# A change to a kernel

A Trainium2 kernel in Tile. Each change is traced through the code before it is run; then its result is given, and at the end why.

## The inputs

From the reference program:

~~~python
D_MODEL = 2048
BATCH = 1
SEQ = 256
DEPTH = 2
HEAD_DIM = 64
ATTN_WIDTH = D_MODEL // 2
ATTN_HEADS = ATTN_WIDTH // HEAD_DIM
DILATED_BRANCHES = ((128, 1), (512, 4), (2048, 16))
ATTN_BLOCK = 128
SSD_WIDTH = D_MODEL // 2
SSD_HEAD_DIM = 64
SSD_HEADS = SSD_WIDTH // SSD_HEAD_DIM
SSD_GROUPS = 2
SSD_STATE = 128
SSD_CONV = 4
SSD_CHUNK = 128
CONV_CH = SSD_WIDTH + 2 * SSD_GROUPS * SSD_STATE
MIX_WIDTH = ATTN_WIDTH + SSD_WIDTH
IN_PROJ = 3 * ATTN_WIDTH + SSD_WIDTH + CONV_CH + SSD_HEADS
D_FF = 4 * D_MODEL
NORM_EPS = 1e-5
kernel_name = "hybrid_ssd_dilated_alibi_block"
_drawn_inputs = setup_inputs
def setup_inputs(seed: int = 0) -> dict:
    key = jax.random.key(seed)
    ks = jax.random.split(key, 16)
    f32 = jnp.float32
    dt0 = jnp.exp(jax.random.uniform(ks[5], (DEPTH, SSD_HEADS), f32,
                                     minval=float(np.log(1e-3)), maxval=float(np.log(1e-1))))
    return {
        "x": jax.random.normal(ks[0], (BATCH, SEQ, D_MODEL), f32),
        "ln1_g": 1.0 + 0.02 * jax.random.normal(ks[1], (DEPTH, D_MODEL), f32),
        "w_in": jax.random.normal(ks[2], (DEPTH, D_MODEL, IN_PROJ), f32) * D_MODEL ** -0.5,
        "conv_w": jax.random.normal(ks[3], (DEPTH, SSD_CONV, CONV_CH), f32) * SSD_CONV ** -0.5,
        "conv_b": 0.02 * jax.random.normal(ks[4], (DEPTH, CONV_CH), f32),
        "dt_bias": dt0 + jnp.log(-jnp.expm1(-dt0)),
        "a_log": jnp.log(jax.random.uniform(ks[6], (DEPTH, SSD_HEADS), f32, minval=1.0, maxval=16.0)),
        "d_skip": 1.0 + 0.1 * jax.random.normal(ks[7], (DEPTH, SSD_HEADS), f32),
        "attn_norm_g": 1.0 + 0.02 * jax.random.normal(ks[8], (DEPTH, ATTN_WIDTH), f32),
        "ssd_norm_g": 1.0 + 0.02 * jax.random.normal(ks[9], (DEPTH, SSD_WIDTH), f32),
        "w_out": jax.random.normal(ks[10], (DEPTH, MIX_WIDTH, D_MODEL), f32) * MIX_WIDTH ** -0.5,
        "ln2_g": 1.0 + 0.02 * jax.random.normal(ks[11], (DEPTH, D_MODEL), f32),
        "w_mlp_in": jax.random.normal(ks[12], (DEPTH, D_MODEL, D_FF), f32) * D_MODEL ** -0.5,
        "w_mlp_out": jax.random.normal(ks[13], (DEPTH, D_FF, D_MODEL), f32) * D_FF ** -0.5,
        "final_norm_g": 1.0 + 0.02 * jax.random.normal(ks[14], (D_MODEL,), f32),
    }
def setup_inputs(seed=0):
    import zlib
    import numpy as np
    out = dict(_drawn_inputs(seed))
    spreads = {}
    factors = {'conv_b': 3.077,
     'attn_norm_g': 4.138,
     'ssd_norm_g': 4.199,
     'ln2_g': 2.817,
     'final_norm_g': 2.784}
    for name, (base, spread) in spreads.items():
        noise = np.random.default_rng([zlib.crc32(name.encode()), seed]).standard_normal(out[name].shape)
        drawn = base * np.exp(spread * noise) if base else spread * noise
        out[name] = __import__('jax').numpy.asarray(drawn.astype(out[name].dtype))
    for name, factor in factors.items():
        out[name] = (out[name] * factor).astype(out[name].dtype)
    return out
~~~

## The kernel

This version passes the check below. Parts that the changes do not touch are left out, as marked.

~~~python
import heapq
from contextlib import ExitStack
import numpy as np
import concourse.bass as bass
import concourse.tile as tile
from concourse import mybir
from concourse._compat import with_exitstack
F32 = mybir.dt.float32
F32R = mybir.dt.float32r
BF16 = mybir.dt.bfloat16
AF = mybir.ActivationFunctionType
ALU = mybir.AluOpType
AX = mybir.AxisListType
P = 128
D = 2048
T = 256
DEPTH = 2
NK = D // P
AW = 1024
HEADS = 16
HD = 64
D_FF = 8192
GF = 1024
NG = D_FF // GF
C_Q, C_K, C_V, C_Z, C_XS, C_BC, C_DT = 0, 1024, 2048, 3072, 4096, 5120, 5632
EPS = 1e-5
NEG = -1e30
SLOPES = [float(np.float32(2.0 ** (-8.0 * (h + 1) / HEADS))) for h in range(HEADS)]
K_ID, K_TRI, K_DIST, K_LNC, K_SEL, K_MASK, K_END = 0, 128, 256, 640, 1024, 1040, 1296
V_G1, V_G2, V_GA, V_GS, V_DS, V_CW, V_CB, V_AL, V_DB, V_END = 0, 32, 64, 80, 96, 112, 208, 232, 264, 296
def shape_constants():
    c = np.zeros((P, K_END), np.float32)
    i = np.arange(P)[:, None]
    j = np.arange(P)[None, :]
    c[:, K_ID:K_ID + P] = i == j
    c[:, K_TRI:K_TRI + P] = i <= j
    c[:, K_MASK:K_MASK + P] = np.where(j < i, NEG, 0.0)
    c[:, K_MASK + P:K_MASK + 2 * P] = np.where(j < i, NEG, 0.0)
    delta = np.concatenate([i - j, P + i - np.arange(2 * P)[None, :]], axis=1)
    count = (delta <= 128).astype(int) + (delta % 4 == 0) + (delta % 16 == 0)
# ... lines 41 to 49 stand in the diff
        self.panel, self.half, self.mm, self.post = panel, half, mm, post
class Panel:
    def __init__(self, src, shape):
        self.src, self.shape = src, shape
        self.raw = None
@with_exitstack
def trunk_kernel(ctx: ExitStack, tc, x_in, w_in, w_dt, w_out, w1, w2, final_g, par_in, cst_in, out):
    nc = tc.nc
    LA = 4
    const = ctx.enter_context(tc.tile_pool(name="const", bufs=1))
    xp = ctx.enter_context(tc.tile_pool(name="xp", bufs=1))
    hp = ctx.enter_context(tc.tile_pool(name="hp", bufs=2))
    rawp = ctx.enter_context(tc.tile_pool(name="rawp", bufs=3))
# ... lines 63 to 69 stand in the diff
    sp = ctx.enter_context(tc.tile_pool(name="sp", bufs=2))
    accp = ctx.enter_context(tc.tile_pool(name="accp", bufs=4, space=bass.MemoryType.PSUM))
    sap = ctx.enter_context(tc.tile_pool(name="sap", bufs=2, space=bass.MemoryType.PSUM))
    sbp = ctx.enter_context(tc.tile_pool(name="sbp", bufs=2, space=bass.MemoryType.PSUM))
    uid = [0]
    def nm(s):
        uid[0] += 1
        return f"{s}_{uid[0]}"
    def k1(s="t1", w=T):
        return k1p.tile([P, w], F32, tag="k1", name=nm(s))
    def k2(s="t2"):
        return k2p.tile([P, 512], F32, tag="k2", name=nm(s))
# ... lines 82 to 87 left out
    def small(w, s="s"):
        return sp.tile([P, w], F32, tag=f"s_{s}", name=nm(s))
    def once(w, s):
        return sp.tile([P, w], F32, tag=f"s_{s}", name=nm(s), bufs=1)
    def split(*parts):
        for hi, lo, src, g in parts:
            if g is None:
                nc.scalar.copy(hi, src)
            else:
                nc.scalar.activation(hi, src, AF.Copy, scale=g)
        for hi, lo, src, g in parts:
            if g is None:
                nc.vector.tensor_tensor(lo, src, hi.bitcast(F32), op=ALU.subtract)
            else:
                nc.vector.scalar_tensor_tensor(lo, src, g, hi.bitcast(F32), op0=ALU.mult, op1=ALU.subtract)
    mm = nc.tensor.matmul
    cst = const.tile([P, K_MASK], F32, name="cst")
    x_sb = xp.tile([P, 2, D], F32, name="x_sb")
    x_view = x_in.rearrange("b (t p) d -> p (b t) d", p=P)
    ident = cst[:, K_ID:K_ID + P]
    tri = cst[:, K_TRI:K_TRI + P]
    par = const.tile([P, V_END], F32, name="par")
    a_bc = const.tile([P, DEPTH, HEADS], F32, name="a_bc")
    ones = const.tile([P, P], F32, name="ones")
    nhalf = const.tile([P, 2], F32, name="nhalf")
    identbf = const.tile([P, P], BF16, name="identbf")
    maskbf = const.tile([P, T], BF16, name="maskbf")
    sel = const.tile([32, HEADS], F32R, name="sel")
    mask = k2("mask")[:, 0:T]
    def load_x(c):
        nc.sync.dma_start(x_sb[:, :, c * 512:(c + 1) * 512], x_view[:, :, c * 512:(c + 1) * 512])
# ... lines 119 to 124 stand in the diff
        nc.vector.tensor_copy(sel, cst[0:32, K_SEL:K_SEL + HEADS])
        nc.scalar.activation(a_bc.rearrange("p l h -> p (l h)"), par[:, V_AL:V_AL + DEPTH * HEADS], AF.Exp)
        nc.vector.tensor_scalar(a_bc, a_bc, -1.0, 0.0, op0=ALU.mult, op1=ALU.add)
    def col(base):
        return par[:, base:base + 1]
    def g1(l, k):
        return col(V_G1 + l * 16 + k)
    def g2(l, k):
        return col(V_G2 + l * 16 + k)
# ... lines 134 to 148 left out
    def spawn(task, delay=1):
        order[0] += 1
        heapq.heappush(tasks, (now[0] + delay, order[0], task))
# ... lines 152 to 158 left out
    def stages(*fs):
        def g():
            for f in fs:
                f()
                yield 1
        spawn(g())
    steps = []
    def whole_and_low(ps, wh, wl, r, k):
        if k < NK - 1:
            mm(ps, wh, r, start=(k == 0), stop=False)
            mm(ps[:, 0:T], wl, r[:, 0:T], start=False, stop=False)
        else:
            mm(ps[:, 0:T], wl, r[:, 0:T], start=False, stop=False)
            mm(ps, wh, r, start=False, stop=True)
    def w_units(units, hT):
        def unit_steps(u):
            st = {}
            panels = [Panel(u["src"](kh), [P, 8, T]) for kh in range(2)]
            def mk(kq):
                def f(hi, lo):
                    if kq == 0:
                        st["ps"] = [acc(), acc()]
                    hv = hi.rearrange("p (k c) -> p k c", k=4)
                    lv = lo.rearrange("p (k c) -> p k c", k=4)
                    h = hT()
                    for ti in range(2):
                        ps = st["ps"][ti]
                        cs = slice(ti * P, (ti + 1) * P)
                        for kk in range(4):
                            k = kq * 4 + kk
                            r = h[k // 8][:, k % 8, :]
                            whole_and_low(ps, hv[:, kk, cs], lv[:, kk, cs], r, k)
                return f
            def post():
                for ti in range(2):
                    u["post"](ti, st["ps"][ti])
            return [Step(panels[kq // 2], kq % 2, mk(kq), post if kq == 3 else None) for kq in range(4)]
        for a in range(0, len(units), 2):
            ss = [unit_steps(u) for u in units[a:a + 2]]
            if a == 0 and len(ss) == 2:
                steps.extend(ss[0][:2] + ss[1][:2] + ss[0][2:] + ss[1][2:])
# ... lines 200 to 229 stand in the diff
        return [hp.tile([P, 8, 512], F32R, tag="h", name=nm("h")) for _ in range(2)]
    def new_m():
        return hp.tile([P, 8, 512], F32R, tag="m", name=nm("m"))
    class Norm:
        def __init__(self, hT=None, g=None):
            self.hT, self.g = hT, g
            self.part = small(8, "ssp").rearrange("p (t c) -> p t c", t=2)
            self.r = None
        def chunk(self, c):
            for t in range(2):
                sq = k2("sq")
                nc.scalar.activation(sq, x_sb[:, t, c * 512:(c + 1) * 512], AF.Square,
                                     accum_out=self.part[:, t, c:c + 1])
        def transposes(self, c):
            for b in range(2):
                ps = sa() if b == 0 else sb()
                for kk in range(2):
                    k = 4 * c + 2 * b + kk
                    for t in range(2):
                        nc.tensor.transpose(ps[:, kk * T + t * P:kk * T + (t + 1) * P],
                                            x_sb[:, t, k * P:(k + 1) * P], ident)
                parts = []
                for kk in range(2):
                    k = 4 * c + 2 * b + kk
                    h = self.hT[k // 8][:, k % 8, :]
                    parts.append((h[:, 0:T], h[:, T:2 * T], ps[:, kk * T:(kk + 1) * T], self.g(k)))
                split(*parts)
        def rstd(self):
            ss = small(2, "ss")
            nc.vector.reduce_sum(ss, self.part, axis=AX.X)
            self.r = finish_rstd(ss, D)
    def finish_rstd(ss, n):
        ms = small(2, "ms")
        nc.vector.tensor_scalar(ms, ss, 1.0 / n, EPS, op0=ALU.mult, op1=ALU.add)
        r = sp.tile([P, 2], F32, tag="rstd", name=nm("rstd"), bufs=6)
        nc.gpsimd.tensor_tensor(r, ms, nhalf, op=ALU.pow)
        return r
    def chunk_task(norm, c):
        norm.chunk(c)
        yield 1
        norm.transposes(c)
    def layer(l, S, S_next):
        def rstdB_task():
            S["norm1"].rstd()
            yield 2
            ps = sb()
            r = S["norm1"].r
            for t in range(2):
                mm(ps[:, t * P:(t + 1) * P], r[:, t:t + 1].to_broadcast([P, P]), ident, start=True, stop=True)
            rb = big.tile([P, T], F32, tag="rstdB", name=nm("rstdB"))
            nc.scalar.copy(rb, ps[:, 0:T])
            S["rb"] = rb
        S["rstdB_task"] = rstdB_task
        def hT1():
            return S["hT1"]
        def joined(ps, n=P, scale=None):
            p2, u = k1("p2"), k1("u")
            if scale is None:
                nc.scalar.copy(p2[:n], ps[:n, T:2 * T])
                nc.vector.tensor_tensor(u[:n], ps[:n, 0:T], p2[:n], op=ALU.add)
            else:
                nc.scalar.mul(p2[:n], ps[:n, T:2 * T], scale)
                nc.vector.scalar_tensor_tensor(u[:n], ps[:n, 0:T], scale, p2[:n], op0=ALU.mult, op1=ALU.add)
            return u
        xs_t, bc_t = {}, {}
        def conv_post(ti, j, ps):
            st = {}
            def scaled():
                st["ub"] = ub = ubp.tile([P, T + 4], F32, tag="ub", name=nm("ub"))
                nc.gpsimd.memset(ub[:, 0:4], 0.0)
                nc.gpsimd.tensor_tensor(ub[:, 4:T + 4], st["u"], S["rb"], op=ALU.mult)
            def last_tap():
                st["a"] = k1("cv")
                nc.scalar.activation(st["a"], st["ub"][:, 4:T + 4], AF.Identity, scale=cw(l, 3, j), bias=cb(l, j))
# ... lines 304 to 308 left out
            def silu():
                if j < 8:
                    if "xs" not in xs_t:
                        xs_t["xs"] = big.tile([P, 8, T], F32, tag="xs", name=nm("xs"))
                    dst = xs_t["xs"][:, j, :]
                else:
                    if "bc" not in bc_t:
                        bc_t["bc"] = big.tile([P, 4, T], F32, tag="bc", name=nm("bc"))
                    dst = bc_t["bc"][:, j - 8, :]
# ... lines 318 to 321 left out
        for u in range(2):
            units.append(dict(src=lambda kh, u=u: kview(w_in, l, kh * 1024, C_BC + u * T, 8, T),
                              post=lambda ti, ps, u=u: conv_post(ti, 8 + 2 * u + ti, ps)))
        for u in range(4):
            units.append(dict(src=lambda kh, u=u: kview(w_in, l, kh * 1024, C_XS + u * T, 8, T),
                              post=lambda ti, ps, u=u: conv_post(ti, 2 * u + ti, ps)))
        sz = {}
        def z_post(j, ps):
# ... lines 330 to 334 left out
                nc.gpsimd.tensor_tensor(v, u, S["rb"], op=ALU.mult)
            def silu():
                nc.scalar.activation(sz["t"][:, j, :], v, AF.Silu)
            stages(scaled, silu)
        for u in range(4):
            units.append(dict(src=lambda kh, u=u: kview(w_in, l, kh * 1024, C_Z + u * T, 8, T),
                              post=lambda ti, ps, u=u: z_post(2 * u + ti, ps)))
        w_units(units, hT1)
        dts = {}
        def dt_mm(hi, lo):
# ... lines 345 to 358 stand in the diff
            if "v" not in vt:
                vt["v"] = big.tile([P, 2, AW], F32, tag="v", name=nm("v"))
            for t in range(2):
                nc.scalar.activation(vt["v"][:, t, c * 512:(c + 1) * 512], ps[t], AF.Copy,
                                     scale=S["norm1"].r[:, t:t + 1])
        for c in range(2):
            x_group(lambda i, c=c: kview(w_in, l, i * 512, C_V + c * 512, 4, 512), NK,
                    lambda k: hT1()[k // 8][:, k % 8, :], lambda ps, c=c: v_post(c, ps))
        ssd = {}
# ... lines 368 to 374 stand in the diff
            xd = once(W, "xd")
            nc.vector.tensor_tensor(s3(xd), s3(ps[:, 0:W]), dtb(l), op=ALU.add)
            yield 1
            e = once(W, "e")
            nc.scalar.activation(e, xd, AF.Abs)
            nc.scalar.activation(e, e, AF.Exp, scale=-1.0)
            yield 1
# ... lines 382 to 389 left out
            nc.vector.tensor_scalar(p, z2, 1.0 / 17.0, 0.0, op0=ALU.mult, op1=ALU.add)
            for n in (15, 13, 11, 9, 7, 5, 3):
                nc.vector.scalar_tensor_tensor(p, p, 1.0 / n, z2, op0=ALU.add, op1=ALU.mult)
            nc.vector.scalar_tensor_tensor(p, p, 1.0, zz, op0=ALU.add, op1=ALU.mult)
            rx = once(W, "rx")
            nc.vector.tensor_scalar(rx, xd, 0.0, 1.0, op0=ALU.max, op1=ALU.mult)
            dt = sp.tile([P, W], F32, tag="dt", name=nm("dt"))
            nc.vector.scalar_tensor_tensor(dt, p, 2.0, rx, op0=ALU.mult, op1=ALU.add)
# ... lines 398 to 404 stand in the diff
            cum = small(W, "cum")
            nc.vector.tensor_copy(cum, ps[:, 0:W])
            ncum = sp.tile([P, W], F32, tag="ncum", name=nm("ncum"))
            nc.vector.tensor_scalar(ncum, cum, -1.0, 0.0, op0=ALU.mult, op1=ALU.add)
            ssd["ncum"] = ncum
            dd = small(HEADS, "dd")
            nc.vector.tensor_tensor(dd, ps[:, W:W + HEADS], cum[:, 0:HEADS], op=ALU.subtract)
            nc.scalar.activation(dd, dd, AF.Exp)
# ... lines 413 to 415 left out
            cs = sp.tile([P, 2, 32], F32, tag="cs", name=nm("cs"), bufs=1)
# ... lines 417 to 423 left out
            cumT = sp.tile([32, 3 * P], F32R, tag="cumT", name=nm("cumT"), bufs=1)
            nc.scalar.copy(cumT[:, 0:T], ps[0:32, 0:T])
            nc.scalar.copy(cumT[:, T:3 * P], ps[0:32, P:T])
            ssd["cumT"] = cumT
            for g in range(2):
                nc.tensor.transpose(ps[:, T + g * P:T + (g + 1) * P], bc[:, g, 0:P], ident)
            bn = big.tile([P, 2, P], F32, tag="bn", name=nm("bn"))
            nc.vector.tensor_copy(bn.rearrange("p g n -> p (g n)"), ps[:, T:2 * T])
            ps = sa()
            for g in range(2):
                for c in range(2):
                    mm(ps[:, (g * 2 + c) * P:(g * 2 + c + 1) * P], bc[:, g, c * P:(c + 1) * P],
                       bc[:, 2 + g, c * P:(c + 1) * P], start=True, stop=True)
            cbs = big.tile([P, 2, T], F32, tag="cbs", name=nm("cbs"))
# ... lines 438 to 444 stand in the diff
            ssd["bn"] = bn
            for g in range(2):
                spawn(ssd_group(g), 1 + 12 * g)
                for i in range(4):
                    spawn(ssd_pair(4 * g + i), 4 + 12 * g + 2 * i)
        def ssd_group(g):
            xs, dt, dtd = xs_t["xs"], ssd["dt"], ssd["dtd"]
            X = big.tile([P, 2, 512], F32, tag="X", name=nm("X"))
            XD = k2("XD")
            ssd["X"].append(X)
            for c in range(2):
                ps = sa()
                for jj in range(4):
                    nc.tensor.transpose(ps[:, jj * P:(jj + 1) * P], xs[:, g * 4 + jj, c * P:(c + 1) * P], ident)
                pv = ps.rearrange("p (h d) -> p h d", h=8)
                h0 = c * HEADS + g * 8
                nc.vector.tensor_tensor(X[:, c, :].rearrange("p (h d) -> p h d", h=8), pv,
                                        dt[:, h0:h0 + 8].unsqueeze(2).to_broadcast([P, 8, HD]), op=ALU.mult)
                if c == 0:
                    nc.vector.tensor_tensor(XD.rearrange("p (h d) -> p h d", h=8), pv,
                                            dtd[:, g * 8:g * 8 + 8].unsqueeze(2).to_broadcast([P, 8, HD]), op=ALU.mult)
                yield 1
            ps = sa()
            mm(ps, ssd["bn"][:, g, :], XD, start=True, stop=True)
            S0 = big.tile([P, 512], F32, tag="S0", name=nm("S0"))
            nc.scalar.copy(S0, ps)
            ssd["S0"].append(S0)
        def ssd_pair(j):
            g = j // 4
            cumT, ncum = ssd["cumT"], ssd["ncum"]
            MT = k2("MT").rearrange("p (h t) -> p h t", h=2)
            CE = k1("CE").rearrange("p (h t) -> p h t", h=2)
            for i in range(2):
                h = 2 * j + i
                ps = sa()
                mm(ps[:, 0:3 * P], sel[:, h:h + 1].to_broadcast([32, P]), cumT, start=True, stop=False)
                mm(ps[:, 0:T], identbf, maskbf, start=False, stop=True)
                E = k1("E")
                for c in range(2):
                    nc.scalar.activation(E[:, c * P:(c + 1) * P], ps[:, c * P:(c + 1) * P], AF.Exp,
                                         bias=ncum[:, c * HEADS + h:c * HEADS + h + 1])
                ec = k1("ec", P)
                nc.scalar.activation(ec, ps[:, T:3 * P], AF.Exp)
                def weigh(i=i, E=E, ec=ec):
                    nc.vector.tensor_tensor(MT[:, i, :], E, ssd["cbs"][:, g, :], op=ALU.mult)
                    nc.gpsimd.tensor_tensor(CE[:, i, :], ec, bc_t["bc"][:, 2 + g, P:T], op=ALU.mult)
                stages(weigh)
# ... lines 492 to 503 stand in the diff
            nc.vector.tensor_tensor(y2, y, sz["t"][:, j, :], op=ALU.mult)
# ... lines 505 to 521 stand in the diff
                mm(ps[:, t:t + 1], ssq[:, t * P:(t + 1) * P], ones[:, 0:1], start=True, stop=True)
            return finish_rstd(ps[:, 0:2], n)
        att = {}
# ... lines 525 to 531 stand in the diff
            att["qk", j, which] = q
            def scaled():
                nc.gpsimd.tensor_tensor(q, u, S["rb"], op=ALU.mult)
            stages(scaled)
            if which == 1:
                t0 = 2 + 4 * (j % 2)
                spawn(att_head(j, 0), t0)
                spawn(att_head(j, 1), t0 + 1)
                spawn(att_pair(j), t0 + 5)
        def att_head(j, i):
# ... lines 542 to 548 left out
            nc.vector.scalar_tensor_tensor(s, cst[:, K_DIST:K_DIST + 3 * P], SLOPES[h], ps[:, 0:3 * P],
                                           op0=ALU.mult, op1=ALU.add)
            nc.vector.tensor_tensor(s, s, cst[:, K_LNC:K_LNC + 3 * P], op=ALU.add)
            nmx, den = small(2, "nmx"), small(2, "dn")
            nc.vector.reduce_max(nmx[:, 0:1], s[:, 0:P], axis=AX.X, negate=True)
            nc.vector.reduce_max(nmx[:, 1:2], s[:, P:3 * P], axis=AX.X, negate=True)
            yield 1
            nc.scalar.activation(s[:, 0:P], s[:, 0:P], AF.Exp, bias=nmx[:, 0:1], accum_out=den[:, 0:1])
            nc.scalar.activation(s[:, P:3 * P], s[:, P:3 * P], AF.Exp, bias=nmx[:, 1:2], accum_out=den[:, 1:2])
# ... lines 558 to 565 stand in the diff
                nc.tensor.transpose(ps[:, b * P:(b + 1) * P], s[:, b * P:(b + 1) * P], ident)
            pt = k2("pt")[:, 0:3 * P]
            if i == 0:
                nc.scalar.copy(pt, ps[:, 0:3 * P])
            else:
                nc.vector.tensor_copy(pt, ps[:, 0:3 * P])
            att["pt", h] = pt
# ... lines 573 to 590 stand in the diff
        for j in range(0, 8, 2):
            for which in range(2):
                w_units([dict(src=lambda kh, c=(C_Q, C_K)[which] + j * P: kview(w_in, l, kh * 1024, c, 8, T),
                              post=lambda ti, ps, w=which, j=j: qk_post(w, j + ti, ps))], hT1)
        def out_post(c, which, ps):
            r = S["r_att"] if which == 2 else S["r_ssd"][which]
            for t in range(2):
                xc = x_sb[:, t, c * 512:(c + 1) * 512]
# ... lines 599 to 606 left out
        def r2_task():
            S["norm2"].rstd()
            r2 = sp.tile([P, 2], F32, tag="r2", name=nm("r2"))
# ... lines 610 to 621 left out
        acts = {}
        def mlp1_post(G, f, ps):
            if f == 0:
                acts[G] = new_m()
            u = joined(ps)
            a = k1("a")
            nc.vector.scalar_tensor_tensor(a, u, 0.0, u, op0=ALU.max, op1=ALU.mult)
            m = acts[G][:, f, :]
            split((m[:, 0:T], m[:, T:2 * T], a, None))
        def mlp1(G):
# ... lines 632 to 672 stand in the diff
    states = [dict() for _ in range(DEPTH)]
    for l in range(DEPTH):
        layer(l, states[l], states[l + 1] if l + 1 < DEPTH else None)
    panels = []
    for s in steps:
        if not panels or panels[-1] is not s.panel:
            if s.panel not in panels[-4:]:
# ... lines 680 to 682 left out
    def load_to(n):
        while loaded[0] < min(n + 1, len(panels)):
            p = panels[loaded[0]]
            w = int(np.prod(p.shape[1:]))
            raw = rawp.tile([P, 2048], F32, tag="raw", name=nm("raw"))
            v = raw[:, 0:w]
# ... lines 689 to 696 stand in the diff
            p.width = w
            loaded[0] += 1
    def convert(s):
# ... lines 700 to 718 stand in the diff
            n0.transposes(h)
# ... lines 720 to 725 stand in the diff
                nxt = steps[i + LA]
                load_to(index[id(nxt.panel)])
                convert(nxt)
                load_to(index[id(nxt.panel)] + 2)
            s.mm(s.hi, s.lo)
            if s.post is not None:
                s.post()
# ... lines 733 to 749 stand in the diff
    from concourse.bass_utils import run_bass_kernel_spmd
    a = {n: np.ascontiguousarray(v) for n, v in inputs.items()}
    w_dt = a["w_in"][:, :, C_DT:].reshape(DEPTH, NK, P, HEADS).transpose(0, 2, 1, 3)
    def channels(v):
        return v.reshape(-1, P).T
    def everywhere(v):
        return np.broadcast_to(v.reshape(1, -1), (P, v.size))
# ... lines 757 to 767 left out
    for name, v in send.items():
        v = np.ascontiguousarray(v)
        arrays[f"in_{name}"] = v
        args.append(nc.dram_tensor(f"in_{name}", v.shape, mybir.dt.from_np(v.dtype), kind="ExternalInput").ap())
    args.append(nc.dram_tensor("out_dram", _OUT, F32, kind="ExternalOutput").ap())
# ... lines 773 to 776 left out
~~~

## The check

Each version is built for the chip and then run in the instruction-level simulator with its race detector on. The run must end, and the outputs must be finite and agree with the reference within bounds. A version can fail by a data race, a semaphore race, a deadlock, NaN or inf, wrong values, a read of memory that it has not written, or a refusal by the build. The simulator fills memory that was never written with NaN and refuses most reads of bytes that still belong to an earlier tile. Tile gives a tile its slot at its first write; tiles of one tag take their slots in the order in which the code first writes them, while other ready work may be reordered; a deadlock over slots is found when the kernel is built. The race detector takes semaphore waits and drains, with what follows from them, as order. Queue order serves between TensorE's matmuls and transposes, except in the row-tile case below; on another engine it does not order a compute instruction's write after an earlier compute instruction's read, whatever the distance. It also counts as data races, when nothing orders them, two engines on one PSUM bank and 32-partition quadrant, reads included; two matmuls from different row tiles of one tiling mode into one bank and quadrant; and two Pool instructions in which different Q7 cores both read or both write the same 16 partitions, the cores being counted from each operand's start partition. A wait on an engine's compute instruction covers its earlier compute instructions. Most reads of SBUF or PSUM bytes last written under another tensor's name are refused, padding included.

## Change 1, to the kernel above

~~~diff
--- before.py
+++ after.py
@@ -41,9 +41,7 @@
     count = np.where(delta >= 0, count, 0)
     c[:, K_DIST:K_DIST + 3 * P] = np.where(count > 0, -delta, 0)
     c[:, K_LNC:K_LNC + 3 * P] = np.where(count > 0, np.log(np.maximum(count, 1)), NEG)
-    for h in range(HEADS):
-        c[h, K_SEL + h] = 1.0
-        c[16 + h, K_SEL + h] = 1.0
+    c[np.arange(P), K_SEL + np.arange(P) % HEADS] = 1.0
     return c
 class Step:
     def __init__(self, panel, half, mm, post=None):
@@ -63,7 +61,7 @@
     hip = ctx.enter_context(tc.tile_pool(name="hip", bufs=LA + 1))
     lop = ctx.enter_context(tc.tile_pool(name="lop", bufs=LA + 1))
     big = ctx.enter_context(tc.tile_pool(name="big", bufs=1))
-    k1p = ctx.enter_context(tc.tile_pool(name="k1p", bufs=7))
+    k1p = ctx.enter_context(tc.tile_pool(name="k1p", bufs=8))
     k2p = ctx.enter_context(tc.tile_pool(name="k2p", bufs=5))
     ubp = ctx.enter_context(tc.tile_pool(name="ubp", bufs=3))
     qkp = ctx.enter_context(tc.tile_pool(name="qkp", bufs=6))
@@ -119,6 +117,7 @@
     def setup():
         nc.gpsimd.memset(ones, 1.0)
         nc.gpsimd.memset(nhalf, -0.5)
+        nc.scalar.activation(small(2, "first"), nhalf, AF.Copy, scale=1.0)
     def setup_late():
         nc.vector.tensor_copy(maskbf, mask)
         nc.vector.tensor_copy(identbf, ident)
@@ -200,30 +199,42 @@
             else:
                 for s in ss:
                     steps.extend(s)
-    def x_group(src, nk, h_of, post):
+    def x_group(src, nk, h_of, post, apart=False):
         st = {}
         panels = [Panel(src(i), [P, 4, 512]) for i in range(nk // 4)]
         def mk(q):
             def f(hi, lo):
                 if q == 0:
                     st["ps"] = [acc(), acc()]
-                hv = hi.rearrange("p (k c) -> p k c", k=2)
-                lv = lo.rearrange("p (k c) -> p k c", k=2)
-                for kk in range(2):
-                    k = q * 2 + kk
-                    a = h_of(k)
+                    st["parts"] = []
+                st["parts"].append((hi, lo))
+                if not apart:
                     for t in range(2):
-                        ps = st["ps"][t]
-                        ah = a[:, t * P:(t + 1) * P]
-                        al = a[:, T + t * P:T + (t + 1) * P]
-                        mm(ps, ah, hv[:, kk, :], start=(k == 0), stop=False)
-                        mm(ps, ah, lv[:, kk, :], start=False, stop=False)
-                        mm(ps, al, hv[:, kk, :], start=False, stop=(k == nk - 1))
+                        products(q, t)
+                else:
+                    products(q, 0)
+                    if q == n - 1:
+                        post(0, st["ps"])
+                        for qq in range(n):
+                            products(qq, 1)
             return f
+        def products(q, t):
+            hi, lo = st["parts"][q]
+            hv = hi.rearrange("p (k c) -> p k c", k=2)
+            lv = lo.rearrange("p (k c) -> p k c", k=2)
+            ps = st["ps"][t]
+            for kk in range(2):
+                k = q * 2 + kk
+                a = h_of(k)
+                ah = a[:, t * P:(t + 1) * P]
+                al = a[:, T + t * P:T + (t + 1) * P]
+                mm(ps, ah, hv[:, kk, :], start=(k == 0), stop=False)
+                mm(ps, ah, lv[:, kk, :], start=False, stop=False)
+                mm(ps, al, hv[:, kk, :], start=False, stop=(k == nk - 1))
         n = nk // 2
+        last = (lambda: post(1, st["ps"])) if apart else (lambda: post(st["ps"]))
         for q in range(n):
-            steps.append(Step(panels[q // 2], q % 2, mk(q),
-                              (lambda: post(st["ps"])) if q == n - 1 else None))
+            steps.append(Step(panels[q // 2], q % 2, mk(q), last if q == n - 1 else None))
     def kview(w, l, r0, c0, nk, nc_):
         return w[l, r0:r0 + nk * P, c0:c0 + nc_].rearrange("(k p) c -> p k c", p=P)
     def new_h():
@@ -345,14 +356,14 @@
             ps = acc()
             dts["ps"] = ps
             h = hT1()
+            w = hi[:, 0:32 * NK].rearrange("p (k c) -> p k c", k=NK)
             for k in range(NK):
-                r = h[k // 8][:, k % 8, :]
-                whole_and_low(ps[0:16, :], hi[:, k * 16:(k + 1) * 16], lo[:, k * 16:(k + 1) * 16], r, k)
+                mm(ps[0:32, :], w[:, k, :], h[k // 8][:, k % 8, :], start=(k == 0), stop=(k == NK - 1))
         def dt_post():
-            u = joined(dts["ps"], 16)
+            u = joined(dts["ps"], 32)
             dts["raw"] = k1("dtr")
-            nc.vector.tensor_tensor(dts["raw"][:16], u[:16], S["rb"][:16], op=ALU.mult)
-            spawn(ssd_prep())
+            nc.vector.tensor_tensor(dts["raw"][:32], u[:32], S["rb"][:32], op=ALU.mult)
+            spawn(ssd_prep(), 2)
         steps.append(Step(Panel(w_dt[l], [P, 16, 16]), 0, dt_mm, dt_post))
         vt = {}
         def v_post(c, ps):
@@ -368,7 +379,8 @@
         def ssd_prep():
             ps = sa()
             for c in range(2):
-                nc.tensor.transpose(ps[:, c * 16:(c + 1) * 16], dts["raw"][:16, c * P:(c + 1) * P], ident[:16, :16])
+                mm(ps[:, c * 16:(c + 1) * 16], dts["raw"][:32, c * P:(c + 1) * P], cst[0:32, K_SEL:K_SEL + HEADS],
+                   start=True, stop=True)
             W = 2 * HEADS
             def s3(t):
                 return t.rearrange("p (c h) -> p c h", c=2)
@@ -398,7 +410,7 @@
             dA = sp.tile([P, W], F32, tag="dA", name=nm("dA"))
             nc.vector.tensor_tensor(s3(dA), s3(dt), a_bc[:, l:l + 1, :].to_broadcast([P, 2, HEADS]), op=ALU.mult)
             ssd["dt"] = dt
-            yield 3
+            yield 2
             ps = sa()
             mm(ps[:, 0:W], tri, dA, start=True, stop=True)
             mm(ps[:, W:W + HEADS], ones, dA[:, 0:HEADS], start=True, stop=True)
@@ -438,7 +450,7 @@
             nc.scalar.copy(cbs.rearrange("p g n -> p (g n)"), ps)
             ssd["cbs"] = cbs
             ssd["S0"], ssd["X"] = [], []
-            ssd["ssq"] = [big.tile([P, T], F32, tag=f"ssq{g}", name=nm("ssq")) for g in range(2)]
+            ssd["ssq"] = [None, None]
             ssd["mix"] = new_m()
             ssd["r"] = [None, None]
             S["mix_ssd"], S["r_ssd"] = ssd["mix"], ssd["r"]
@@ -492,12 +504,16 @@
                 yield 1 + i
             py = sa()
             X, S0 = ssd["X"][g], ssd["S0"][g]
-            for i in range(2):
-                o = (2 * j + i - 8 * g) * HD
-                dst = py[i * HD:(i + 1) * HD, :]
-                mm(dst[:, 0:P], X[:, 0, o:o + HD], MT[:, i, 0:P], start=True, stop=True)
-                mm(dst[:, P:T], X[:, 1, o:o + HD], MT[:, i, P:T], start=True, stop=False)
-                mm(dst[:, P:T], S0[:, o:o + HD], CE[:, i, :], start=False, stop=True)
+            for part in range(3):
+                for i in range(2):
+                    o = (2 * j + i - 8 * g) * HD
+                    dst = py[i * HD:(i + 1) * HD, :]
+                    if part == 0:
+                        mm(dst[:, 0:P], X[:, 0, o:o + HD], MT[:, i, 0:P], start=True, stop=True)
+                    elif part == 1:
+                        mm(dst[:, P:T], X[:, 1, o:o + HD], MT[:, i, P:T], start=True, stop=False)
+                    else:
+                        mm(dst[:, P:T], S0[:, o:o + HD], CE[:, i, :], start=False, stop=True)
             y = k1("y")
             nc.vector.scalar_tensor_tensor(y, xs_t["xs"][:, j, :], dsk(l, j), py[:, 0:T], op0=ALU.mult, op1=ALU.add)
             y2 = k1("y2")
@@ -505,17 +521,19 @@
             yield 1
             m = ssd["mix"][:, j, :]
             split((m[:, 0:T], m[:, T:2 * T], y2, gssd(l, j)))
-            add_square(ssd["ssq"][g], y2, j % 4 == 0)
+            ssd["ssq"][g] = add_square(ssd["ssq"][g], y2)
             if j % 4 == 3:
                 yield 2
                 ssd["r"][g] = channel_rstd(ssd["ssq"][g], 512)
-        def add_square(ssq, y, first):
-            if first:
+        def add_square(ssq, y):
+            if ssq is None:
+                ssq = sp.tile([P, T], F32, tag="ssq", name=nm("ssq"))
                 nc.gpsimd.tensor_tensor(ssq, y, y, op=ALU.mult)
             else:
                 sq = k1("sqy")
                 nc.gpsimd.tensor_tensor(sq, y, y, op=ALU.mult)
                 nc.gpsimd.tensor_tensor(ssq, ssq, sq, op=ALU.add)
+            return ssq
         def channel_rstd(ssq, n):
             ps = sa()
             for t in range(2):
@@ -525,7 +543,6 @@
         def qk_post(which, j, ps):
             if "mix" not in att:
                 att["mix"] = new_m()
-                att["ssq"] = big.tile([P, T], F32, tag="ssqa", name=nm("ssqa"))
                 S["mix_att"] = att["mix"]
             u = joined(ps, scale=HD ** -0.5 if which == 0 else None)
             q = qkp.tile([P, T], F32, tag="qk", name=nm("qk"))
@@ -558,8 +575,8 @@
             yield 1
             rd = small(2, "rd")
             nc.vector.reciprocal(rd, den)
-            nc.gpsimd.tensor_scalar(s[:, 0:P], s[:, 0:P], rd[:, 0:1], 1.0, op0=ALU.mult, op1=ALU.mult)
-            nc.gpsimd.tensor_scalar(s[:, P:3 * P], s[:, P:3 * P], rd[:, 1:2], 1.0, op0=ALU.mult, op1=ALU.mult)
+            nc.vector.tensor_scalar(s[:, 0:P], s[:, 0:P], rd[:, 0:1], 1.0, op0=ALU.mult, op1=ALU.mult)
+            nc.vector.tensor_scalar(s[:, P:3 * P], s[:, P:3 * P], rd[:, 1:2], 1.0, op0=ALU.mult, op1=ALU.mult)
             yield 1
             ps = sb()
             for b in range(3):
@@ -573,18 +590,21 @@
         def att_pair(j):
             po = sb()
             v = vt["v"]
-            for i in range(2):
-                c = (2 * j + i) * HD
-                pt = att["pt", 2 * j + i]
-                dst = po[i * HD:(i + 1) * HD, :]
-                mm(dst[:, 0:T], v[:, 0, c:c + HD], pt[:, 0:T], start=True, stop=False)
-                mm(dst[:, P:T], v[:, 1, c:c + HD], pt[:, T:3 * P], start=False, stop=True)
+            for part in range(2):
+                for i in range(2):
+                    c = (2 * j + i) * HD
+                    pt = att["pt", 2 * j + i]
+                    dst = po[i * HD:(i + 1) * HD, :]
+                    if part == 0:
+                        mm(dst[:, 0:T], v[:, 0, c:c + HD], pt[:, 0:T], start=True, stop=False)
+                    else:
+                        mm(dst[:, P:T], v[:, 1, c:c + HD], pt[:, T:3 * P], start=False, stop=True)
             o = k1("o")
             nc.scalar.copy(o, po[:, 0:T])
             yield 1
             m = att["mix"][:, j, :]
             split((m[:, 0:T], m[:, T:2 * T], o, gatt(l, j)))
-            add_square(att["ssq"], o, j == 0)
+            att["ssq"] = add_square(att.get("ssq"), o)
             if j == 7:
                 yield 3
                 S["r_att"] = channel_rstd(att["ssq"], AW)
@@ -632,41 +652,83 @@
             w_units([dict(src=lambda kh, u=u: kview(w1, l, kh * 1024, G * GF + u * T, 8, T),
                           post=lambda ti, ps, u=u: mlp1_post(G, 2 * u + ti, ps)) for u in range(4)],
                     lambda: S["hT2"])
+        def mlp2_add(c, t, ps):
+            xc = x_sb[:, t, c * 512:(c + 1) * 512]
+            nc.vector.scalar_tensor_tensor(xc, ps[t], S["r2"][:, t:t + 1], xc, op0=ALU.mult, op1=ALU.add)
         def mlp2_post(G, c, ps):
             for t in range(2):
-                xc = x_sb[:, t, c * 512:(c + 1) * 512]
-                nc.vector.scalar_tensor_tensor(xc, ps[t], S["r2"][:, t:t + 1], xc, op0=ALU.mult, op1=ALU.add)
-            if G == NG - 1:
-                if l + 1 < DEPTH:
-                    if c == 0:
-                        start_layer(l + 1, S_next)
-                    spawn(chunk_task(S_next["norm1"], c))
-                    if c == 3:
-                        spawn(S_next["rstdB_task"](), 2)
-                else:
-                    if c == 0:
-                        S["fin"] = Norm()
-                    S["fin"].chunk(c)
+                mlp2_add(c, t, ps)
+            if G < NG - 1:
+                return
+            if l + 1 < DEPTH:
+                if c == 0:
+                    start_layer(l + 1, S_next)
+                spawn(chunk_task(S_next["norm1"], c))
+                if c == 3:
+                    spawn(S_next["rstdB_task"](), 2)
+            else:
+                if c == 0:
+                    S["fin"] = Final()
+                spawn(S["fin"].chunk(c))
+        def mlp2_last(t, ps):
+            mlp2_add(3, t, ps)
+            S["fin"].finish(t)
         def mlp2(G):
             for c in range(4):
+                final = l == DEPTH - 1 and G == NG - 1 and c == 3
                 x_group(lambda i, c=c: kview(w2, l, G * GF + i * 512, c * 512, 4, 512), 8,
-                        lambda k: acts[G][:, k, :], lambda ps, c=c: mlp2_post(G, c, ps))
+                        lambda k: acts[G][:, k, :],
+                        mlp2_last if final else lambda ps, c=c: mlp2_post(G, c, ps), apart=final)
         mlp1(0)
         for G in range(NG):
             if G + 1 < NG:
                 mlp1(G + 1)
             mlp2(G)
     def first_norm(n):
-        n.chunk(0)
         n.transposes(2)
         yield 1
-        n.chunk(1)
         n.transposes(3)
+        n.chunk(2)
         yield 1
-        n.chunk(2)
         n.chunk(3)
         setup_late()
         spawn(states[0]["rstdB_task"]())
+    class Final:
+        def __init__(self):
+            self.g = big.tile([P, D], F32, tag="v", name="final_g")
+            nc.sync.dma_start(self.g, final_g.partition_broadcast(P))
+            self.part = small(8, "ssp").rearrange("p (t c) -> p t c", t=2)
+        def square(self, t, c):
+            nc.scalar.activation(k2("sq"), x_sb[:, t, c * 512:(c + 1) * 512], AF.Square,
+                                 accum_out=self.part[:, t, c:c + 1])
+        def chunk(self, c):
+            for t in range(2):
+                self.square(t, c)
+            yield 1
+            for t in range(2):
+                xc = x_sb[:, t, c * 512:(c + 1) * 512]
+                nc.gpsimd.tensor_tensor(xc, xc, self.g[:, c * 512:(c + 1) * 512], op=ALU.mult)
+            if c == 2:
+                self.most = small(2, "most")
+                nc.vector.reduce_sum(self.most, self.part[:, :, 0:3], axis=AX.X)
+                nc.vector.tensor_scalar(self.most, self.most, 1.0 / D, EPS, op0=ALU.mult, op1=ALU.add)
+        def finish(self, t):
+            self.square(t, 3)
+            ms = small(2, "ms")
+            r = small(2, "fr")
+            nc.vector.scalar_tensor_tensor(ms[:, 0:1], self.part[:, t, 3:4], 1.0 / D, self.most[:, t:t + 1],
+                                           op0=ALU.mult, op1=ALU.add)
+            nc.gpsimd.tensor_tensor(r[:, 0:1], ms[:, 0:1], nhalf[:, 0:1], op=ALU.pow)
+            for c in (0, 2, 1, 3):
+                cs = slice(c * 512, (c + 1) * 512)
+                xc = x_sb[:, t, cs]
+                if c < 2:
+                    nc.scalar.activation(xc, xc, AF.Copy, scale=r[:, 0:1])
+                elif c == 2:
+                    nc.vector.tensor_scalar(xc, xc, r[:, 0:1], 1.0, op0=ALU.mult, op1=ALU.mult)
+                else:
+                    nc.vector.scalar_tensor_tensor(xc, xc, r[:, 0:1], self.g[:, cs], op0=ALU.mult, op1=ALU.mult)
+                nc.sync.dma_start(out[0, t * P:(t + 1) * P, cs], xc)
     def start_layer(l, S):
         S["hT1"] = new_h()
         S["norm1"] = Norm(S["hT1"], lambda k: g1(l, k))
@@ -689,8 +751,10 @@
             v = v.rearrange("p (a b) -> p a b", a=p.shape[1])
             if loaded[0] == 0:
                 for h in range(2):
+                    load_x(h)
+                    if h == 0:
+                        nc.sync.dma_start(par, par_in)
                     nc.sync.dma_start(v[:, 4 * h:4 * h + 4, :], p.src[:, 4 * h:4 * h + 4, :])
-                    load_x(h)
             else:
                 nc.sync.dma_start(v, p.src)
             p.raw = raw
@@ -700,19 +764,22 @@
         w = s.panel.width
         n = min(1024, w)
         src = s.panel.raw[:, s.half * 1024:s.half * 1024 + n]
-        s.hi = hip.tile([P, 1024], F32R, tag="hi", name=nm("hi"))[:, 0:n]
-        s.lo = lop.tile([P, 1024], F32R, tag="lo", name=nm("lo"))[:, 0:n]
-        split((s.hi, s.lo, src, None))
+        s.hi = hip.tile([P, 1024], F32R, tag="hi", name=nm("hi"))
+        s.lo = lop.tile([P, 1024], F32R, tag="lo", name=nm("lo"))
+        if w == 256:
+            both = s.hi[:, 0:2 * n].rearrange("p (k c) -> p k c", k=NK)
+            split((both[:, :, 0:16], both[:, :, 16:32], src.rearrange("p (k c) -> p k c", k=NK), None))
+        else:
+            split((s.hi, s.lo, src, None))
     with tc.manual_schedule():
-        nc.sync.dma_start(cst[:, 0:K_DIST], cst_in[:, 0:K_DIST])
-        nc.sync.dma_start(par, par_in)
+        setup()
+        nc.sync.dma_start(cst[:, 0:K_TRI], cst_in[:, 0:K_TRI])
         load_to(1)
         load_x(2)
         load_to(2)
         load_x(3)
-        nc.sync.dma_start(cst[:, K_DIST:K_MASK], cst_in[:, K_DIST:K_MASK])
+        nc.sync.dma_start(cst[:, K_TRI:K_MASK], cst_in[:, K_TRI:K_MASK])
         nc.sync.dma_start(mask, cst_in[:, K_MASK:K_END])
-        setup()
         start_layer(0, states[0])
         n0 = states[0]["norm1"]
         for h in range(2):
@@ -720,6 +787,8 @@
             convert(steps[h])
         for s in steps[2:LA]:
             convert(s)
+        for h in range(2):
+            n0.chunk(h)
         spawn(first_norm(n0))
         for i, s in enumerate(steps):
             if i + LA < len(steps):
@@ -733,17 +802,6 @@
             s.hi = s.lo = None
             tick()
         assert not tasks
-        gf = big.tile([P, D], F32, tag="v", name="gf")
-        nc.sync.dma_start(gf, final_g.partition_broadcast(P))
-        fin = states[-1]["fin"]
-        fin.rstd()
-        for t in range(2):
-            for c in range(4):
-                o = k2("o")
-                cs = slice(c * 512, (c + 1) * 512)
-                nc.vector.scalar_tensor_tensor(o, x_sb[:, t, cs], fin.r[:, t:t + 1], gf[:, cs],
-                                               op0=ALU.mult, op1=ALU.mult)
-                nc.sync.dma_start(out[0, t * P:(t + 1) * P, cs], o)
 _OUT = (1, T, D)
 def kernel(**inputs):
     import concourse.bacc as bacc
~~~

### Trace

**Step 1. Hunks in order.**
- Constants: selector rows become `c[np.arange(P), K_SEL + np.arange(P) % HEADS] = 1.0`.
- `k1p` goes from 7 to 8 slots.
- `setup` gains an activation into a new `s_first` tile.
- `x_group` is restructured: `products`, list `st["parts"]`, `apart`.
- dt projection: one 32-row product instead of 16 rows; `ssd_prep` spawned at delay 2.
- `ssd_prep`: transposes become selector matmuls; a `yield 3` becomes 2.
- `ssq` tiles move from `big` (three tags) to `sp` tag `ssq`, two slots.
- `ssd_pair` and `att_pair`: matmul order across column halves.
- Softmax scaling moves from Pool to Vector.
- `mlp2` splits into `mlp2_add`, `mlp2_post`, `mlp2_last`; class `Final` replaces the tail loop.
- `first_norm`, load order and `convert` change.

**Step 2. Selector values.** Row r has a one in column r % 16. Rows 0 to 31 equal the old `c[h]` and `c[16 + h]` rows. The visible readers, `sel` and the new matmul, both take `cst[0:32, ...]`. The values agree.

**Step 3. `x_group`, ordinary case.** For q = 0, `products(0,0)` issues k = 0, 1 into `ps[0]`, with `start=(k == 0)` on the first product only; `products(0,1)` does so into `ps[1]`. Each is its own `acc()` tile, so a start in one bank does not clear the other's bits. For nk = 16 the last trip q = 7 covers k = 14, 15 and stops at 15. `n` and `products` are bound before any step runs.

**Step 4. `x_group`, `apart`.** Here nk = 8 and n = 4. Steps q = 0..3 issue into `ps[0]` only; at q = 3 `post(0, ...)` runs, then all four q are replayed into `ps[1]`. Are the four `hi` and `lo` tiles still held? Each pool has LA + 1 = 5 slots, and these are the kernel's last four steps. At the first, `i + LA < len(steps)` is already false, so nothing is converted over them. Setting `s.hi = None` does not matter, since `parts` keeps the handles. Vector reads `ps[0]` while PE writes `ps[1]`: different banks.

**Step 5. dt conversion.** `w == 256` holds only for the [P, 16, 16] panel; the other visible panels are 8·256 and 4·512 = 2048 wide. `n` = 256, so `both` is `s.hi[:, 0:512]` as 16 by 32. Columns 0:16 receive the high parts, 16:32 the low parts, filling all 512 words. `dt_mm` reads `hi[:, 0:32 * NK]`, the same 512. The `lo` tile of this step is never written, but never read either, so it takes no slot.

**Step 6. dt product.** k = 0 starts, k = 15 stops, with a full 512-wide moving operand. Rows 0:16 hold the high weights, rows 16:32 the low weights; `joined(..., 32)` adds the two activation halves. All 32 rows of `raw` are written. The matmul contracts them with `cst[0:32, K_SEL:...]`, so output column h is row h plus row 16 + h: the correct sum, with the small low-low product extra. The two writes go to columns 0:16 and 16:32 as finished groups, so the second start clearing bits harms nothing. Both use row tile 0. Output [128, 16] matches the old layout.

**Step 7. Reordered column halves.** In `py`, i = 0 uses partitions 0:64 and i = 1 uses 64:128. The zero region, per the Trainium skill's PSUM page, is bank by written quadrants, so the halves cannot clear each other. Within a half, part 0 ends before part 1 starts; part 2 then accumulates onto columns P:T, whose bits part 1 set. `att_pair` has one start per half and then accumulates. The contraction is 128 rows throughout, so row tiles do not differ.

**Step 8. `ssq` with two slots.** Can three be live at once? With E the tick at which `ssd_prep` ends, pair 3 starts at E + 10 and pays yields 1 + 2, 1 and 2, so group 0 is consumed near E + 16. Group 1 first writes near E + 16 + 4 = E + 20. With dt at tick D, the v groups take 16 steps and the first q and k units 8, so `att_pair(0)` is spawned at D + 24 and first writes near D + 24 + 7 + 1 = D + 32. A deadlock would need E at about D + 16 or later. The visible yields start at 2 and add 1, 1 and 2; some lines are left out, so E is not fixed exactly. A value near D + 10 leaves several ticks. The change of delay and yield cancels after that yield. In the next layer all the old ones were consumed.

**Step 9. Space.** Growth: +1024 for `k1`, +2048 for `ssq`, −3072 in `big`, and `s_first`, `s_most`, `s_fr` at two padded 32-byte slots each, +192. The net is about 192 bytes. A rough visible total is: consts 6848, `x_sb` 16384, `hp` 65536, raw 24576, `hi` and `lo` 40960, `big` about 38900, `k1` 8192, `k2` 10240, `ub` 3120, `qk` 6144, `sp` about 6850, near 227750 of 229376. Some tiles are not printed, and a 16 KiB reserve would already exclude the earlier version at 227560. Nothing shown makes 192 bytes decisive, though the margin is thin.

**Step 10. Start-up.** `setup()` writes `nhalf` before Scalar reads it. `cst[:, 0:K_TRI]` brings the identity before the transposes; `cst[:, K_TRI:K_MASK]` covers tri, distances, counts and selector. `par` is loaded inside the first panel's load, before `transposes` uses `g1`. Chunks 0 and 1 are squared before the loop, 2 and 3 in `first_norm`, then `rstdB_task` is spawned: all eight `part` columns are written. Chunks 2 and 3 are transposed at the first two resumes, before the fifth step needs k = 8.

**Step 11. `Final`.** Tag `v` is reused after attention in layer 1 is over. `chunk(c)` for c = 0, 1, 2 squares, yields, then multiplies by gain on Pool. Could `finish` run before chunk 2's second half? It is spawned at the end of group c = 2; its pieces take two ticks, and `finish(0)` comes in the fourth step after. `most` is therefore written. `finish` squares chunk 3 unscaled, adds `part[:, t, 3:4] / D` to `most`, which holds the other three plus EPS, and raises to −0.5. Chunks 0 to 2 get r only, chunk 3 gets r and gain: each gain is applied once. Only written columns of `ms` and `r` are read. Scale on Scalar is a [P, 1] SBUF operand, which is legal. The output DMAs cover 2 by 4 blocks.

**Step 12. Softmax scaling on Vector.** SBUF operands and a [P, 1] scalar, all from partition 0: legal, and ordered by Tile.

**Step 13. Weighing.** No printed line fails. The riskiest new access is the replay of four `hi`/`lo` pairs in the last group, closed by `bufs=LA + 1` and `if i + LA < len(steps)`. Remaining doubts are the two `ssq` slots and the thin space margin. The forecast is that the check passes.

Verdict before the run: it passes the check (chance of passing: 85 in 100).

### Result

The version passed the check.

## Why change 1 passed

A near version deadlocked:

~~~text
DeadlockException: Deadlock detected!
Tile y2_453_2264 (needed by I-2265, InstTensorTensor from kernel.py::515) is waiting for a slot of tag 'k1' of pool 'k1p' (bufs=7); all of that tag's slots are held by E_430_2167, E_440_2211, ec_431_2170, ec_441_2214, u_446_2246, u_449_2251, y_452_2262.
Tile raw_494_2409 (needed by I-2410, InstDMACopy from kernel.py::755) is waiting for a slot of tag 'raw' of pool 'rawp' (bufs=3); all of that tag's slots are held by raw_415_2105, raw_438_2191, raw_464_2294.
If the tiles on a line above must be live at the same time, raise bufs= for their tag or give some of them another tag.
  line 824, in kernel: with tile.TileContext(nc) as tc:
~~~

From that version to this one (the hunks that bear on the fault; 19 others are left out):

~~~diff
--- before.py
+++ after.py
@@ -59,5 +62,5 @@
     lop = ctx.enter_context(tc.tile_pool(name="lop", bufs=LA + 1))
     big = ctx.enter_context(tc.tile_pool(name="big", bufs=1))
-    k1p = ctx.enter_context(tc.tile_pool(name="k1p", bufs=7))
+    k1p = ctx.enter_context(tc.tile_pool(name="k1p", bufs=8))
     k2p = ctx.enter_context(tc.tile_pool(name="k2p", bufs=5))
     ubp = ctx.enter_context(tc.tile_pool(name="ubp", bufs=3))
@@ -484,18 +490,17 @@
                 h = 2 * j + i
                 ps = sa()
-                mm(ps[:, 0:3 * P], sel[:, h:h + 1].to_broadcast([32, P]), cumT, start=True, stop=True)
+                mm(ps[:, 0:3 * P], sel[:, h:h + 1].to_broadcast([32, P]), cumT, start=True, stop=False)
+                mm(ps[:, 0:T], identbf, maskbf, start=False, stop=True)
                 E = k1("E")
                 for c in range(2):
-                    nc.vector.tensor_scalar(E[:, c * P:(c + 1) * P], ps[:, c * P:(c + 1) * P],
-                                            ncum[:, c * HEADS + h:c * HEADS + h + 1], 0.0, op0=ALU.add, op1=ALU.min)
+                    nc.scalar.activation(E[:, c * P:(c + 1) * P], ps[:, c * P:(c + 1) * P], AF.Exp,
+                                         bias=ncum[:, c * HEADS + h:c * HEADS + h + 1])
                 ec = k1("ec", P)
                 nc.scalar.activation(ec, ps[:, T:3 * P], AF.Exp)
-                def decay(E=E):
-                    nc.scalar.activation(E, E, AF.Exp)
                 def weigh(i=i, E=E, ec=ec):
                     nc.vector.tensor_tensor(MT[:, i, :], E, ssd["cbs"][:, g, :], op=ALU.mult)
                     nc.gpsimd.tensor_tensor(CE[:, i, :], ec, bc_t["bc"][:, 2 + g, P:T], op=ALU.mult)
-                stages(decay, weigh)
-                yield 1 + 2 * i
+                stages(weigh)
+                yield 1 + i
             py = sa()
             X, S0 = ssd["X"][g], ssd["S0"][g]
~~~

The easiest place to break was the slot count of tag `k1`. In the near version an `ssd_pair` starting at tick s runs `stages(decay, weigh)`. Its two `weigh` stages come at s+2 and s+3, and its `y` and `y2` at s+4. The next pair starts two ticks later, so its `E` and `ec` tiles are written at s+2 and s+3 and weighed at s+4 and s+5.

At `y2` the message counts seven holders: two `E`, two `ec`, two `u` and `y`, against `bufs=7`. `y` cannot go until `y2` has been written. The others likely wait for readers that the code issues later, and `y2` waits for them: a cycle. The `raw` line is likely a consequence of the same stall.

`tc.tile_pool(name="k1p", bufs=8)` gives `y2` the eighth slot. The new version also exponentiates straight into `E` and uses `stages(weigh)` with `yield 1 + i`. The weighs then come one tick after each `E`, and `y2` at s+3.

The rule comes from the message: tiles of one tag that must be live together need that many slots. Which of the two edits suffices alone for this code is not run. The kernel before the change had seven slots and passed, already with `stages(weigh)`.

The trace in hindsight. One sentence of step 8 does not hold: "A deadlock would need E at about D + 16 or later." By the step's own ticks group 0 is consumed near E + 16, before group 1 first writes near E + 20, so with the attention tile at most two `ssq` tiles of a layer are live, whatever E is. The pass was forecast, but the trace did not close the risk that the near version shows. `k1` appears only as "goes from 7 to 8 slots" in step 1 and as bytes in step 9 (+1024, 8192 in all); its live tiles were never counted. The ticks of step 8 and the slot count for `hi` and `lo` in step 4 recount correctly.

Step 8 rested partly on left-out lines, which hide some of the work of `ssd_prep`; step 9 on a partial space total. The pass settles both for the build: no `ssq` deadlock was found and the space fits. It also settles the simulator result of the `Final` and dt paths, but nothing about the chip.

To carry over. When staggered tasks share one slot tag, count, at the point where each new tile is first written, the tiles still awaiting later-issued readers, those that this write itself reads and the new tile, and compare with `bufs`. Recount when a stage or a delay between a tile's write and its last read changes.
